# A change to a kernel

A Trainium2 kernel in raw Bass. Each change is traced through the code before it is run; then its result is given, and at the end why.

## The inputs

From the reference program:

~~~python
D_MODEL = 1024
BATCH = 1
SEQ = 2048
DEPTH = 1
CONV_WIDTH = 1024
CONV_KERNEL = 31
N_HEADS = 8
QK_NOPE_DIM = 128
QK_ROPE_DIM = 64
V_DIM = 128
Q_LORA_RANK = 256
KV_LORA_RANK = 256
ATTN_WIDTH = N_HEADS * V_DIM
ROPE_THETA = 10000.0
Q_BLOCK = 128
EPS = 1e-6
IN_SIZES = (
    CONV_WIDTH,
    CONV_WIDTH,
    CONV_WIDTH,
    Q_LORA_RANK,
    KV_LORA_RANK,
    QK_ROPE_DIM,
    ATTN_WIDTH,
    D_MODEL,
    D_MODEL,
)
IN_COLS = 3 * CONV_WIDTH + Q_LORA_RANK + KV_LORA_RANK + QK_ROPE_DIM + ATTN_WIDTH + 2 * D_MODEL
kernel_name = 'hybrid_conformer_mla_block'
_drawn_inputs = setup_inputs
def setup_inputs(seed: int = 0) -> dict:
    key = jax.random.key(seed)
    ks = jax.random.split(key, 24)
    f32 = jnp.float32
    def nrm(k, shape, fan_in, mult=1.0):
        return jax.random.normal(k, shape, f32) * (mult * fan_in ** -0.5)
    def gain(k, shape):
        return 1.0 + 0.02 * jax.random.normal(k, shape, f32)
    x = jax.random.normal(ks[0], (BATCH, SEQ, D_MODEL), f32)
    c = jax.random.normal(ks[1], (BATCH, D_MODEL), f32)
    offsets = jax.random.randint(ks[2], (BATCH, 1), 0, 2048, jnp.int32)
    positions = (offsets + jnp.arange(SEQ, dtype=jnp.int32)[None, :]).astype(jnp.int32)
    return {
        'x': x,
        'c': c,
        'positions': positions,
        'w_ada': nrm(ks[3], (DEPTH, D_MODEL, 3 * D_MODEL), D_MODEL, 0.5),
        'b_ada': 0.02 * jax.random.normal(ks[4], (DEPTH, 3 * D_MODEL), f32),
        'norm_w': gain(ks[5], (DEPTH, D_MODEL)),
        'w_in': nrm(ks[6], (DEPTH, D_MODEL, IN_COLS), D_MODEL),
        'conv_w': nrm(ks[7], (DEPTH, CONV_KERNEL, CONV_WIDTH), CONV_KERNEL),
        'conv_b': 0.02 * jax.random.normal(ks[8], (DEPTH, CONV_WIDTH), f32),
        'conv_ln_w': gain(ks[9], (DEPTH, CONV_WIDTH)),
        'conv_ln_b': 0.02 * jax.random.normal(ks[10], (DEPTH, CONV_WIDTH), f32),
        'w_conv_out': nrm(ks[11], (DEPTH, CONV_WIDTH, D_MODEL), CONV_WIDTH),
        'q_norm_w': gain(ks[12], (DEPTH, Q_LORA_RANK)),
        'w_uq': nrm(ks[13], (DEPTH, Q_LORA_RANK, N_HEADS * (QK_NOPE_DIM + QK_ROPE_DIM)), Q_LORA_RANK),
        'kv_norm_w': gain(ks[14], (DEPTH, KV_LORA_RANK)),
        'w_ukv': nrm(ks[15], (DEPTH, KV_LORA_RANK, N_HEADS * (QK_NOPE_DIM + V_DIM)), KV_LORA_RANK),
        'w_attn_out': nrm(ks[16], (DEPTH, ATTN_WIDTH, D_MODEL), ATTN_WIDTH),
        'w_out': nrm(ks[17], (DEPTH, D_MODEL, D_MODEL), D_MODEL),
        'final_norm_w': gain(ks[18], (D_MODEL,)),
    }
def setup_inputs(seed=0):
    import zlib
    import numpy as np
    out = dict(_drawn_inputs(seed))
    spreads = {}
    factors = {'b_ada': 8.0,
     'norm_w': 8.0,
     'conv_b': 28.959,
     'conv_ln_w': 39.264,
     'conv_ln_b': 39.882,
     'q_norm_w': 8.0,
     'w_uq': 5.661,
     'kv_norm_w': 8.0,
     'final_norm_w': 8.573}
    for name, (base, spread) in spreads.items():
        noise = np.random.default_rng([zlib.crc32(name.encode()), seed]).standard_normal(out[name].shape)
        drawn = base * np.exp(spread * noise) if base else spread * noise
        out[name] = __import__('jax').numpy.asarray(drawn.astype(out[name].dtype))
    for name, factor in factors.items():
        out[name] = (out[name] * factor).astype(out[name].dtype)
    return out
~~~

## The kernel

This version passes the check below. Parts that the changes do not touch are left out, as marked.

~~~python
from contextlib import ExitStack
import concourse.bass as bass
from concourse import mybir
ALU = mybir.AluOpType
ACT = mybir.ActivationFunctionType
AX = mybir.AxisListType
F32 = mybir.dt.float32
F32R = mybir.dt.float32r
BF16 = mybir.dt.bfloat16
I32 = mybir.dt.int32
P = 128
D = 1024
KT = D // P
S = 2048
TC = 512
NC_ = S // TC
TAPS = 31
H = 8
NOPE, ROPE, VD = 128, 64, 128
# ... lines 20 to 33 left out
R_C, R_NORM, R_BADA, R_CONVB, R_LNW, R_LNB, R_QN, R_KVN, R_END = 0, 8, 16, 40, 48, 56, 64, 66, 68
# ... lines 35 to 42 left out
        self.w_ada, self.b_ada, self.norm_w, self.w_in = ins["w_ada"], ins["b_ada"], ins["norm_w"], ins["w_in"]
# ... lines 44 to 50 left out
        self.gate_dram = dram("gate_dram", [P, D], F32)
        self.ckv_dram = dram("ckv_dram", [2, P, LT, S], F32)
        self.kr_dram = dram("kr_dram", [2, ROPE, S], F32)
        self.trig_dram = dram("trig_dram", [P, S], F32)
# ... lines 55 to 65 left out
        sb = lambda n, s, d: ctx.enter_context(nc.sbuf_tensor(n, s, d))
        self.ident = sb("ident", [P, P], F32)
        self.ident16 = sb("ident16", [P, P], BF16)
        self.mask = sb("mask", [P, P], BF16)
        self.mean_mat = sb("mean_mat", [P, P], F32)
        self.eps = sb("eps", [P, 1], F32)
        self.prm_t = sb("prm_t", [P, R_END], F32)
        self.taps_t = sb("taps_t", [P, KT * TAPS], F32)
        self.cact = sb("cact", [P, KT], F32)
def front_phase(k):
    nc = k.nc
    PRE = 5
    KINDS = ["glu", "val", "ga", "gb", "agate"]
# ... lines 79 to 84 left out
    PAD = TAPS - 1
# ... lines 86 to 92 left out
    GCOLS = 128
    N_GATE = D // GCOLS
# ... lines 95 to 105 left out
    ZW = TC
# ... lines 107 to 111 left out
    KH = KT // 2
# ... lines 113 to 117 left out
    KEY = PRE - 1
    KHALF = 2 * TC
    with ExitStack() as ctx:
        sb = lambda n, s, d: ctx.enter_context(nc.sbuf_tensor(n, s, d))
        sems = []
        def sem(name):
            sems.append(nc.alloc_semaphore(name))
            return sems[-1]
        raw = k.raw
        wada0 = sb("wada_gate", [P, KT, GCOLS], F32)
        w_hi = [sb(f"w_hi{i}", [P, KT, P], F32R) for i in range(2)]
        w_lo = [sb(f"w_lo{i}", [P, KT, P], F32R) for i in range(2)]
        u = sb("u", [P, PAD + S], F32)
        acc = sb("acc", [P, S], F32)
        sg = sb("sg", [P, S], F32)
        lat = sb("lat", [P, LT, S], F32)
        stage = lat[:, LT - 1, :].rearrange("p (c n) -> p c n", c=NC_)
        part = sb("part", [P, 2, LT, TC], F32)
# ... lines 136 to 156 stand in the diff
        z_rows = lambda h: slice(h % H * P, (h % H + 1) * P)
        z_cols = lambda h: slice(h // H * ZW, (h // H + 1) * ZW)
# ... lines 159 to 165 stand in the diff
        last_chunk = lambda half: [half[:, 2 * i:2 * i + 2, :] for i in range(QB)]
        x_at = (spare(u[:, PAD:]) + spare(acc[:]) + last_chunk(k.under_h[-1][0]) + last_chunk(k.under_h[-1][1]) + spare(sg[:])
                + spare(part[:].rearrange("p h t n -> p (h t n)")))
        ps_ada = ps[:, 3, 0:2 * KT]
        ps_par = ps[:, 7, :]
# ... lines 171 to 176 left out
        params_t = sem("params_t")
# ... lines 178 to 193 left out
        chunk_mm = sem("chunk_mm")
        chunk_out = sem("chunk_out")
        stored = sem("stored")
        val_used = sem("val_used")
# ... lines 198 to 211 left out
        trig_out = sem("trig_out")
# ... lines 213 to 216 left out
        inverted = sem("inverted")
        scaled = sem("lat_scaled")
        part_hi_done, part_lo_done = sem("part_hi_done"), sem("part_lo_done")
# ... lines 220 to 228 stand in the diff
        gate_step = sem("ada_gate_step")
        gate_begun = sem("ada_gate_begun")
        last_out = [sem(f"last_out{i}") for i in range(NC_)]
# ... lines 232 to 240 left out
        w_ada = k.w_ada.rearrange("o (t p) n -> p (o t) n", p=P)
# ... lines 242 to 244 left out
        def kind_of(tile):
            return TILES[tile - PRE] if tile >= PRE else ("key", 0) if tile == KEY else ("latent", tile)
        def mm_no(tile, c):
            if tile >= LAST:
                return LAST * NC_ + LAST_ORDER.index((tile, c)) + 1
# ... lines 250 to 252 left out
        def out_no(tile, c):
            if tile >= LAST:
                return outs_before(LAST) + LAST_ORDER.index((tile, c)) + 1
            return 2 * c + tile + 1 if tile < 2 else outs_before(tile) + c + 1
# ... lines 257 to 262 left out
        def copy_half(eng, copy, half):
            for j in range(TT):
# ... lines 265 to 268 left out
                copy(k.v_st[V_AT[q]][:, half * HH:(half + 1) * HH, r, :],
                     ps[:, V_BANKS[(j * 2 + half) % len(V_BANKS)], :].rearrange("p (h n) -> p h n", n=VD)).then_inc(
# ... lines 271 to 275 left out
        def bank(tile, c):
            return tile % 2 * NC_ + c
        with nc.Block() as block:
            @block.sync
            def _(sp):
                def row(r, n, src, landed):
                    sp.dma_start(prm[r:r + n, :], src.rearrange("o (t p) -> (o t) p", p=P)).then_inc(landed, 16)
# ... lines 283 to 285 left out
                def ada(j):
                    for kh in range(2):
                        sp.dma_start(wada_at[j][kh], w_ada[:, kh * KH:(kh + 1) * KH, chunk(j)]).then_inc(ada_in[j], 16)
                def tile_weights(tile):
                    slot = tile % 2
                    if tile == KEY:
                        for to, at, n in ((0, 0, ROPE), (ROPE, ROPE // 2, ROPE // 2), (ROPE + ROPE // 2, 0, ROPE // 2)):
                            sp.dma_start(raw[slot][:, :, to:to + n],
                                         w_in[:, :, C_KPE + at:C_KPE + at + n]).then_inc(raw_in[slot], 16)
                        return
                    kind, i = kind_of(tile)
                    col = PRE_COLS[tile] if tile < PRE else COLS[kind] + i * P
                    sp.dma_start(raw[slot][:], w_in[:, :, col:col + P]).then_inc(raw_in[slot], 16)
                def store_part(n):
                    a, c = divmod(n, NC_)
                    dst = k.ckv_dram[:, :, :, chunk(c)] if a else k.qlat_dram[c].rearrange("p h t n -> h p t n")
                    sp.wait_ge(part_hi_done, n + 1)
# ... lines 303 to 308 stand in the diff
                ada(1)
                for r in rows[1:]:
                    row(*r, params_in)
# ... lines 312 to 323 left out
                sp.dma_start(ang.bitcast(I32), k.positions.to_broadcast([P, S])).then_inc(pos_in, 16)
                sp.wait_ge(lo_made, 4)
                tile_weights(5)
                sp.wait_ge(trig_done, 2)
                sp.dma_start(k.trig_dram, ang).then_inc(trig_out, 16)
                store_part(0)
# ... lines 330 to 344 stand in the diff
                store_part(NC_ + 1)
                sp.wait_ge(kr_split, 2)
                sp.dma_start(k.kr_dram[1], ang[0:ROPE, :]).then_inc(kr_out, 16)
# ... lines 348 to 352 left out
                for tile in range(PRE + 2, LAST):
                    kind, i = kind_of(tile)
                    sp.wait_ge(lo_made, tile + 1)
                    tile_weights(tile + 2)
# ... lines 357 to 362 stand in the diff
                        sp.dma_start(k.conv_dram[(ready - 1) * P:ready * P, :], acc[:]).then_inc(conv_out, 16)
                def store_last(ns):
                    for n in ns:
                        tile, c = LAST_ORDER[n]
                        i = kind_of(tile)[1]
                        sp.wait_ge(chunk_out, out_no(tile, c))
                        sp.dma_start(k.bgate_dram[i * P:(i + 1) * P, chunk(c)], stage[:, n % NC_, :]).then_inc(
                            last_out[n % NC_], 16)
                def next_load(to, src):
                    sp.dma_start(to, src).then_inc(next_in, 16)
# ... lines 373 to 381 left out
                for part_no, to in ((0, k.ckv_hi), (1, k.ckv_lo)):
                    sp.dma_start(to[:].bitcast(F32), k.ckv_dram[part_no]).then_inc(ckv_in, 16)
                store_last((3, 4))
                sp.wait_ge(trig_out, 16)
                sp.wait_ge(chunk_mm, mm_no(LAST + 1, 1))
                for to, src in first_weights(k):
                    sp.dma_start(to, src).then_inc(head_in, 16)
                for c in range(2):
                    next_load(k.qlat[c][:].bitcast(F32), k.qlat_dram[c])
                next_load(k.trig[:], k.trig_dram)
                store_last((5, 6, 7))
                v_rows = k.v_dram.rearrange("(h p) j n -> p h j n", p=P)
                for q in range(TT // VB):
# ... lines 395 to 398 left out
                    if q == 0:
                        sp.wait_ge(kr_out, 32)
                        for part_no, to in ((0, k.kr_hi2), (1, k.kr_lo2)):
                            next_load(to[0:ROPE].bitcast(F32), k.kr_dram[part_no])
                            next_load(to[ROPE:P].bitcast(F32), k.kr_dram[part_no])
# ... lines 404 to 409 stand in the diff
                sp.wait_ge(next_in, 16 * 7)
                sp.wait_ge(v_out[0], 32)
                sp.wait_ge(v_out[1], 16)
            @block.scalar
            def _(act):
                def split_hi(tile):
# ... lines 416 to 420 left out
                    act.activation(weights(tile)[0][:], raw[tile % 2][:], ACT.Copy).then_inc(hi_made, 1)
                def square_x(i):
# ... lines 423 to 427 left out
                    if i % QB == QB - 1:
                        s = ss[:, g * QB:(g + 1) * QB]
                        act.wait_ge(sums_done, (g + 1) * QB)
                        act.activation(s, s, ACT.Sqrt, scale=1.0 / D, bias=k.eps[:]).then_inc(root_done, 1)
# ... lines 432 to 438 left out
                def evict(tile, c):
                    act.wait_ge(chunk_mm, mm_no(tile, c))
                    act.activation(lat[:, tile % LT, chunk(c)], ps[:, bank(tile, c), :], ACT.Copy).then_inc(chunk_out, 1)
                def square(n):
                    c = n % NC_
                    act.wait_ge(chunk_out, out_no(1 + 2 * (n // NC_), c))
# ... lines 445 to 451 left out
                def hi_of(n):
# ... lines 453 to 460 left out
                    act.activation(part_hi, lat[:, :, chunk(c)], ACT.Copy).then_inc(part_hi_done, 1)
# ... lines 462 to 464 left out
                act.activation(k.cact[:], ps_par[:, C_COL:C_COL + KT], ACT.Silu).then_inc(cact_done, 1)
# ... lines 466 to 489 left out
                act.activation(ang[0:ROPE, :], ang[0:ROPE, :], ACT.Sin, bias=halfpi[0:ROPE, :]).then_inc(trig_done, 1)
                act.activation(ang[ROPE:P, :], ang[ROPE:P, :], ACT.Sin, scale=freqs[ROPE:P, 1:2]).then_inc(trig_done, 1)
# ... lines 492 to 506 left out
                def ln_means():
                    for c in range(NC_):
                        act.wait_ge(ln_dev, c + 1)
                        act.activation(mean[:, chunk(c)], ps[:, NC_ + c, :], ACT.Copy, scale=float(KT)).then_inc(ln_mean, 1)
                        act.activation(sg[:, chunk(c)], sg[:, chunk(c)], ACT.Square).then_inc(ln_squared, 1)
                def ln_roots():
                    for c in range(NC_):
                        act.wait_ge(ln_var_mm, c + 1)
                        act.activation(spread[:, chunk(c)], ps[:, c, :], ACT.Sqrt, bias=k.eps[:]).then_inc(ln_root, 1)
                def silu(h):
                    i, s = h % H, h % Z_SLOTS
                    act.wait_ge(z_scaled, h + 1)
                    act.activation(z_conv[s], z_conv[s], ACT.Silu, scale=k.prm_t[:, R_LNW + i:R_LNW + i + 1],
                                   bias=k.prm_t[:, R_LNB + i:R_LNB + i + 1]).then_inc(z_silu, 1)
# ... lines 521 to 530 left out
                for tile in range(PRE, LAST):
                    kind, i = kind_of(tile)
                    for c in range(NC_):
# ... lines 534 to 547 stand in the diff
                            act.wait_ge(part_lo_out, 16 * NC_)
                            act.activation(kr_hi, ang[0:ROPE, :], ACT.Copy).then_inc(kr_split, 1)
                            hi_of(NC_)
# ... lines 551 to 558 left out
                    if tile == PRE:
# ... lines 560 to 565 left out
                for n in range(2 * NC_):
# ... lines 567 to 572 left out
                    act.activation(stage[:, n % NC_, :], ps[:, bank(tile, c), :], FUNC["bgate"]).then_inc(chunk_out, 1)
# ... lines 574 to 577 left out
                    if n == 2 * NC_ - 2:
                        for half in range(2):
                            act.wait_ge(wv_in[half], 16 * LT)
                            act.activation(k.wv_hi[half][:], wv_raw[half], ACT.Copy).then_inc(wv_hi_made, 1)
                        act.wait_ge(head_in, 16 * 4)
                        act.activation(k.wh[:], k.head_raw[:], ACT.Copy).then_inc(head_hi_made, 1)
                copy_half(act, lambda to, src: act.activation(to, src, ACT.Copy), 0)
            @block.gpsimd
            def _(pool):
                pool.memset(k.ident[:], 0.0).then_inc(consts, 1)
                pool.memset(k.mask[:], 0.0).then_inc(consts, 1)
                pool.memset(k.mean_mat[:], 1.0 / D).then_inc(consts, 1)
                pool.memset(k.eps[:], EPS).then_inc(consts, 1)
                pool.wait_ge(consts, 4)
                pool.affine_select(out=k.ident[:], in_=k.ident[:], compare_op=ALU.not_equal, fill=1.0, base=0,
# ... lines 593 to 596 left out
                pool.tensor_copy(k.ident16[:], k.ident[:]).then_inc(consts, 1)
                pool.memset(halfpi[:], TWO_PI / 4).then_inc(filled, 1)
                pool.memset(u[:, 0:PAD], 0.0).then_inc(filled, 1)
                def scale_x(g):
                    pool.wait_ge(rstd_done, g + 1)
                    for i in range(g * QB, (g + 1) * QB):
                        pool.tensor_scalar(x_at[i], x_at[i], ss[:, i:i + 1], 1.0,
                                           ALU.mult, ALU.mult).then_inc(x_scaled, 1)
                def split_lo(tile):
# ... lines 606 to 618 stand in the diff
                    if n:
                        pool.wait_ge(part_lo_out, 16 * n)
                    pool.tensor_tensor(part_lo, lat[:, :, chunk(c)], part_hi.bitcast(F32),
                                       ALU.subtract).then_inc(part_lo_done, 1)
                scale_x(0)
                split_lo(0)
                split_lo(1)
                for g in range(1, NC_):
# ... lines 627 to 642 stand in the diff
                split_lo(7)
                lo_of(NC_ + 2)
                lo_of(NC_ + 3)
# ... lines 646 to 651 left out
                for tile in range(PRE + 1, N_TILES):
                    if tile == TAIL + 2:
                        pool.wait_ge(conv_out, 16 * H)
                        pool.wait_ge(stored, last_store("agate"))
# ... lines 656 to 666 left out
            def _(dve):
# ... lines 668 to 672 left out
                for j in range(ADA_J):
# ... lines 674 to 688 left out
                    if j == 2:
                        dve.wait_ge(params_t, 2)
                        dve.tensor_copy(k.prm_t[:], ps_par[:, 0:R_END]).then_inc(params_sb, 1)
                        dve.tensor_copy(k.taps_t[:], ps_par[:, P:P + KT * TAPS]).then_inc(params_sb, 1)
                dve.wait_ge(params_sb, 2)
                dve.wait_ge(ada_mm, ADA_J)
                dve.scalar_tensor_tensor(shift[:], ps_ada[:, 0:KT], float(D), k.prm_t[:, R_BADA:R_BADA + KT],
                                         ALU.mult, ALU.add).then_inc(ada_vec, 1)
                dve.scalar_tensor_tensor(gain[:], ps_ada[:, KT:2 * KT], float(D),
                                         k.prm_t[:, R_BADA + KT:R_BADA + 2 * KT], ALU.mult, ALU.add).then_inc(ada_vec, 1)
# ... lines 699 to 701 left out
                dve.tensor_tensor(gain[:], gain[:], k.prm_t[:, R_NORM:R_NORM + KT], ALU.mult).then_inc(ada_vec, 1)
                for n in range(N_PIECE):
# ... lines 704 to 706 left out
                    dve.tensor_copy(hi, full[n % 2]).then_inc(h_hi_done, 1)
                    dve.wait_ge(h_hi_done, n + 1)
                    dve.tensor_tensor(lo, full[n % 2], hi.bitcast(F32), ALU.subtract).then_inc(h_lo_done, 1)
                    if n % QB == QB - 1 and n < TT - QB:
                        invert_x(n // QB + 1)
                def sum_squares(n):
                    dve.wait_ge(squared, n + 1)
                    dve.tensor_tensor(sq[:, n % 2, 0, :], sq[:, n % 2, 0, :], sq[:, n % 2, 1, :],
                                      ALU.add).then_inc(summed, 1)
# ... lines 716 to 720 left out
                for n, angle in enumerate([
                        lambda: dve.tensor_copy(ang, ang.bitcast(I32)),
                        lambda: dve.tensor_scalar(ang, ang, freqs[:, 0:1], None, ALU.mult),
                        lambda: dve.tensor_scalar(turns, ang, 1.0 / TWO_PI, MAGIC, ALU.mult, ALU.add),
                        lambda: dve.tensor_scalar(turns, turns, MAGIC, None, ALU.subtract),
                        lambda: dve.scalar_tensor_tensor(ang, turns, -C1, ang, ALU.mult, ALU.add),
                        lambda: dve.scalar_tensor_tensor(ang, turns, -C2, ang, ALU.mult, ALU.add),
                        lambda: dve.scalar_tensor_tensor(ang, turns, -C3, ang, ALU.mult, ALU.add),
                        lambda: dve.tensor_scalar(ang, ang, PI_BELOW, -PI_BELOW, ALU.min, ALU.max),
                        lambda: dve.scalar_tensor_tensor(cs, cs, -1.0, cs, ALU.mult, ALU.min)]):
# ... lines 731 to 733 left out
                def normalise(n):
# ... lines 735 to 738 left out
                    dve.reciprocal(root, root).then_inc(inverted, 1)
                    dve.wait_ge(inverted, n + 1)
                    for t in range(LT):
# ... lines 742 to 777 stand in the diff
                    banks = slice(2 * h, 2 * h + 2)
                    if h:
                        dve.wait_ge(kpe_step, 3)
                    dve.tensor_tensor(rope_tmp, ps[ROPE:P, banks, :].rearrange("p c n -> p (c n)"), ang[ROPE:P, cols],
                                      ALU.mult).then_inc(kpe_step, 1)
                    dve.tensor_tensor(ang[0:ROPE, cols], ps[0:ROPE, banks, :].rearrange("p c n -> p (c n)"),
                                      ang[0:ROPE, cols], ALU.mult).then_inc(kpe_step, 1)
                    dve.wait_ge(kpe_step, 3 * h + 2)
                    dve.sem_inc(kpe_read, 2)
                    dve.tensor_tensor(ang[0:ROPE, cols], ang[0:ROPE, cols], rope_tmp, ALU.add).then_inc(kpe_step, 1)
                normalise(NC_)
                dve.wait_ge(kr_split, 1)
                dve.tensor_tensor(ang[0:ROPE, :], ang[0:ROPE, :], kr_hi.bitcast(F32), ALU.subtract).then_inc(kr_split, 1)
# ... lines 791 to 796 left out
                def convolve(i):
                    for c in range(NC_):
                        dve.wait_ge(chunk_mm, mm_no(PRE + i * len(KINDS) + 1, c))
                        dve.wait_ge(chunk_out, out_no(PRE + i * len(KINDS), c))
                        if i and c == 0:
                            dve.wait_ge(stats_done, i)
                        dve.tensor_tensor(u[:, PAD + c * TC:PAD + (c + 1) * TC],
                                          ps[:, (PRE + i * len(KINDS) + 1) % 2 * NC_ + c, :], sg[:, chunk(c)],
                                          ALU.mult).then_inc(val_used, 1)
                    dve.wait_ge(val_used, (i + 1) * NC_)
# ... lines 807 to 809 left out
                    dve.tensor_scalar(acc[:], u[:, 0:S], tap(0), k.prm_t[:, R_CONVB + i:R_CONVB + i + 1],
                                      ALU.mult, ALU.add).then_inc(conv_tap, 1)
                    for n in range(1, TAPS):
                        dve.wait_ge(conv_tap, i * (TAPS - 1) + n)
                        dve.scalar_tensor_tensor(acc[:], u[:, n:n + S], tap(n), acc[:], ALU.mult,
                                                 ALU.add).then_inc(conv_tap if n < TAPS - 1 else conv_done, 1)
                def gather(i):
                    dve.wait_ge(conv_done, i + 1)
                    if i == 0:
                        dve.wait_ge(part_lo_done, 2 * NC_)
                        dve.tensor_copy(mean, acc[:]).then_inc(mean_step, 1)
# ... lines 821 to 823 left out
                    dve.tensor_tensor(dev, acc[:], mean, ALU.subtract).then_inc(dev_done, 1)
                    dve.wait_ge(dev_done, i)
                    dve.scalar_tensor_tensor(mean, dev, 1.0 / (i + 1), mean, ALU.mult, ALU.add).then_inc(mean_step, 1)
                    part_of = i / (i + 1)
                    if i == 1:
                        dve.wait_ge(part_hi_out, 16 * 2 * NC_)
                        dve.wait_ge(part_lo_out, 16 * 2 * NC_)
                        dve.scalar_tensor_tensor(spread, dev, part_of, dev, ALU.mult, ALU.mult).then_inc(stats_done, 1)
                        return
                    dve.wait_ge(mean_step, i + 1)
                    dve.scalar_tensor_tensor(dev, dev, part_of, dev, ALU.mult, ALU.mult).then_inc(dev_squared, 1)
                    dve.wait_ge(dev_squared, i - 1)
                    dve.tensor_tensor(spread, spread, dev, ALU.add).then_inc(stats_done, 1)
# ... lines 837 to 839 left out
                def normalise_z(h):
# ... lines 841 to 846 left out
                    dve.tensor_tensor(z_conv[s], z_conv[s], spread[:, z_cols(h)], ALU.mult).then_inc(z_scaled, 1)
                def gate_z(h):
                    s = h % Z_SLOTS
                    dve.wait_ge(z_silu, h + 1)
                    dve.tensor_tensor(z_conv[s], z_conv[s], z_gate[s], ALU.mult).then_inc(z_done, 1)
# ... lines 852 to 857 stand in the diff
                                             ALU.add).then_inc(ln_dev, 1)
                for c in range(NC_):
                    dve.wait_ge(ln_squared, c + 1)
                    dve.scalar_tensor_tensor(spread[:, chunk(c)], sg[:, chunk(c)], float(KT), spread[:, chunk(c)], ALU.mult,
                                             ALU.add).then_inc(ln_sum, 1)
# ... lines 863 to 876 left out
                copy_half(dve, lambda to, src: dve.tensor_copy(to, src), 1)
            @block.tensor
            def _(pe):
                def bank_free(tile, c):
                    kind, i = kind_of(tile)
                    if kind == "val":
                        pe.wait_ge(val_used, i * NC_ + c + 1)
                    elif kind == "key":
                        pe.wait_ge(kpe_read, c + 1)
                    else:
                        pe.wait_ge(chunk_out, out_no(tile, c))
# ... lines 888 to 894 left out
                def turn_x(n):
                    g, t = divmod(n, KT)
                    b = X_BANKS[g][t % 4]
                    if t == 0:
# ... lines 899 to 902 left out
                        if g >= 2:
                            pe.wait_ge(chunk_out, 2 * (g - 1))
# ... lines 905 to 907 left out
                    for j in range(QB):
                        at = x_at[g * QB + j][:, t // 4, t % 4 * P:(t % 4 + 1) * P]
                        mm = pe.transpose(ps[:, b, j * P:(j + 1) * P], at, k.ident[:])
# ... lines 911 to 913 left out
                pe.transpose(ps_par[:, C_COL:C_COL + KT], prm[R_C:R_C + KT, :],
                             k.ident[0:KT, 0:KT]).then_inc(c_turned, 1)
                ada_products(0)
                for n in range(AHEAD):
# ... lines 918 to 924 stand in the diff
                mm.then_inc(params_t, 1)
                ada_products(2)
                ada_products(3)
                pe.wait_ge(lo_made, 2)
                for n in range(N_PIECE):
                    g, t = divmod(n, KT)
                    pe.wait_ge(h_lo_done, n + 1)
                    for tile in range(2):
                        wh, wl = weights(tile)
                        mm = split3(pe, ps[:, bank(tile, g), :], wh[:, t, :], wl[:, t, :], k.h_hi[g][:, t, :],
# ... lines 935 to 943 left out
                def mean_of(n):
                    b = MEAN_BANK[n]
                    pe.wait_ge(summed, n + 1)
                    if n < NC_:
# ... lines 948 to 954 stand in the diff
                MEANS = {(2, 0): (0, 1), (3, 0): (2,), (3, 1): (3,), (5, 0): (4, 5), (6, 0): (6,), (6, 1): (7,)}
                ROOTS = {(3, c): c + 1 for c in range(NC_)}
                ROOTS.update({(5, 2): 5, (5, 3): 6, (6, 2): 7, (6, 3): 8})
                def ln_means():
                    pe.wait_ge(stats_done, H)
                    for c in range(NC_):
                        bank_free(TAIL, c)
                        pe.matmul(ps[:, NC_ + c, :], k.mean_mat[:], mean[:, chunk(c)], start=True, stop=True).then_inc(ln_mm, 1)
                def ln_variances():
                    for c in range(NC_):
                        bank_free(TAIL + 1, c)
                        pe.wait_ge(ln_sum, c + 1)
                        pe.matmul(ps[:, c, :], k.mean_mat[:], spread[:, chunk(c)], start=True,
                                  stop=True).then_inc(ln_var_mm, 1)
                def project(tile, c):
                    wh, wl = weights(tile)
                    for t in range(KT):
                        mm = split3(pe, ps[:, bank(tile, c), :], wh[:, t, :], wl[:, t, :], k.h_hi[c][:, t, :],
                                    k.h_lo[c][:, t, :], t == 0, t == KT - 1)
                    mm.then_inc(chunk_mm, 1)
                for tile in range(2, LAST):
                    pe.wait_ge(lo_made, tile + 1)
                    for c in range(NC_):
                        for n in MEANS.get((tile, c), ()):
# ... lines 979 to 998 stand in the diff
                            ln_variances()
                for n in range(2 * NC_):
# ... lines 1001 to 1003 left out
                    bank_free(tile - 2, c)
                    project(tile, c)
                pe.wait_ge(ckv_in, 32)
                for m in range(2 * TT):
# ... lines 1008 to 1010 left out
                    if m < len(V_BANKS):
                        pe.wait_ge(chunk_out, out_no(*LAST_ORDER[m]))
# ... lines 1013 to 1015 left out
                    for t in range(LT):
                        mm = split3(pe, ps[:, V_BANKS[m % len(V_BANKS)], :], k.ckv_hi[:, t, q], k.ckv_lo[:, t, q],
# ... lines 1018 to 1028 left out
def attention_phase(k):
# ... lines 1030 to 1033 left out
    RING = 5
    BLOCKS = [(g, b) for g in ORDER for b in range(QB)]
    TILES = [(g, j) for g in ORDER for j in range(QB * (g + 1))]
    N_CHUNK = sum(g + 1 for g, _ in BLOCKS)
# ... lines 1038 to 1111 left out
    with ExitStack() as ctx:
        sb = lambda n, s, d: ctx.enter_context(nc.sbuf_tensor(n, s, d))
        sem = lambda n: ctx.enter_context(nc.semaphore(n))
# ... lines 1115 to 1131 left out
        ps = ctx.enter_context(nc.psum_tensor("ps_ring", [P, RING, TC], F32))
# ... lines 1133 to 1191 left out
        with nc.Block() as block:
# ... lines 1193 to 1263 left out
            def _(pe):
# ... lines 1265 to 1270 left out
                def project(e, at, n, prol):
                    kind, c = e
                    use = N_CHUNK + n
                    bank = ps[:, use % RING, :]
# ... lines 1275 to 1327 left out
                def times_v(at, n):
                    g, j = TILES[n]
                    r = max(0, j - QB * g)
                    if j == 0:
                        pe.wait_ge(o_done, at.i * QB + (ORDER.index(g) + O_CREDIT))
# ... lines 1333 to 1359 left out
            def _(act):
                def run(ev, at, prol=False):
                    number = order_of(ev)
                    for kind, n in ev:
                        if kind == "W":
                            act.wait_ge(raw_in, at.i * (16 * N_RAW) + 32 * N_RAW)
                            act.wait_ge(proj_mm, at.i * N_PROJ + N_PROJ)
                            act.activation(wh[:], raw[:], ACT.Copy).then_inc(w_hi_made, 1)
                        elif kind in ("QN", "K"):
                            m = number[kind, n]
                            bank = ps[:, (N_CHUNK + m) % RING, :]
# ... lines 1371 to 1377 left out
                        elif kind == "OW":
                            act.wait_ge(next_w_in, 32)
                            act.activation(k.o_w0_hi[:], k.o_raw[0][:], ACT.Copy).then_inc(next_w_hi, 1)
                        elif kind == "OA":
                            act.wait_ge(next_a_in, 16)
                            act.activation(k.o_a0_hi[:, n, :], k.o_v[:, n, :], ACT.Copy).then_inc(next_a_hi, 1)
                        elif kind == "RH":
                            act.wait_ge(rope_sum, n + 1 if prol else at.i * NC_ + (NC_ + n + 1))
                            act.activation(qr[0:ROPE, n * TC:(n + 1) * TC], ra[n % 2][:], ACT.Copy).then_inc(rope_hi, 1)
                        elif kind == "VS":
                            i = at.i + 1 if n < 2 else at.i
                            act.wait_ge(v_in[n % 2], i * 32 + 16 * (n // 2 + 1))
                            if not prol:
                                act.wait_ge(pv_done, at.tile((TILES.index((2, n * QB + QB - 1)) + 1 if n < 2 else 0)
# ... lines 1392 to 1417 left out
            def _(dve):
                dve.sem_inc(t_lo, LO_CREDIT)
                dve.sem_inc(o_done, O_CREDIT)
                def run(ev, at, prol=False):
                    number = order_of(ev)
                    for kind, n in ev:
                        if kind in ("QN", "K"):
                            m = number[kind, n]
                            bank = ps[:, (N_CHUNK + m) % RING, :]
# ... lines 1427 to 1436 left out
                        elif kind == "RA":
                            m = number["QR", n]
                            bank = ps[:, (N_CHUNK + m) % RING, :]
# ... lines 1440 to 1459 left out
                        elif kind == "S":
                            g, b = BLOCKS[n]
                            for c in range(g + 1):
                                width = TC if c < g else (b + 1) * P
                                to = nmax[:, n, c:c + 1] if g else nbias[:, n:n + 1]
# ... lines 1465 to 1536 left out
def output_phase(k):
    nc = k.nc
    N = NC_
    BANKS = 6
# ... lines 1541 to 1548 left out
    with ExitStack() as ctx:
        sb = lambda n, s, d: ctx.enter_context(nc.sbuf_tensor(n, s, d))
        sem = lambda n: ctx.enter_context(nc.semaphore(n))
# ... lines 1552 to 1563 left out
        ps = ctx.enter_context(nc.psum_tensor("o_ps", [P, BANKS, TC], F32))
        gate_row, norm_row = (r[:].rearrange("p t n -> p (t n)") for r in raw)
# ... lines 1566 to 1804 left out
def build(nc, ins, out, phases=PHASES):
    with ExitStack() as ctx:
        k = Kernel(nc, ctx, ins, out)
        with ExitStack() as uctx:
# ... lines 1809 to 1811 left out
            uctx.enter_context(nc.sbuf_tensor("under_raw1", [P, KT, P], F32))
# ... lines 1813 to 1833 left out
        with ExitStack() as hctx:
# ... lines 1835 to 1837 left out
            k.raw = [hctx.enter_context(nc.sbuf_tensor(f"raw{i}", [P, KT, P], F32)) for i in range(2)]
            if "front" in phases:
                front_phase(k)
        with ExitStack() as actx:
            actx.enter_context(nc.sbuf_tensor("attn_begun", [P, ATTN_HELD], F32))
# ... lines 1843 to 1870 left out
~~~

## The check

Each version is built for the chip and then run in the instruction-level simulator with its race detector on. The run must end, and the outputs must be finite and agree with the reference within bounds. A version can fail by a data race, a semaphore race, a deadlock, NaN or inf, wrong values, a read of memory that it has not written, or a refusal by the build. The simulator fills memory that was never written with NaN and refuses most reads of bytes that still belong to an earlier tile. The race detector takes semaphore waits and drains, with what follows from them, as order. Queue order serves between TensorE's matmuls and transposes, except in the row-tile case below; on another engine it does not order a compute instruction's write after an earlier compute instruction's read, whatever the distance. It also counts as data races, when nothing orders them, two engines on one PSUM bank and 32-partition quadrant, reads included; two matmuls from different row tiles of one tiling mode into one bank and quadrant; and two Pool instructions in which different Q7 cores both read or both write the same 16 partitions, the cores being counted from each operand's start partition. A wait on an engine's compute instruction covers its earlier compute instructions. Most reads of SBUF or PSUM bytes last written under another tensor's name are refused, padding included.

## Change 1, to the kernel above

~~~diff
--- before.py
+++ after.py
@@ -136,21 +136,21 @@
         part_hi, part_lo = part[:, 0].bitcast(F32R), part[:, 1].bitcast(F32R)
         freqs = sb("freqs", [P, 2], F32)
         halfpi = sb("halfpi", [P, 1], F32)
-        prm = sb("prm", [R_END, P], F32)
+        gate_acc = sb("gate_acc", [P, GCOLS], F32)
+        prm = gate_acc[0:R_END]
         ss = sb("ss", [P, TT], F32)
         shift = sb("shift", [P, KT], F32)
         gain = sb("gain", [P, KT], F32)
         ps = ctx.enter_context(nc.psum_tensor("ps_proj", [P, 2 * NC_, TC], F32))
         ang, turns = u[:, PAD:], sg[:]
         sq = acc[:].rearrange("p (i t n) -> p i t n", i=2, t=LT)
-        wada = [wada0, ang[:, 0:KT * GCOLS].rearrange("p (t n) -> p t n", t=KT)]
-        gate_row, gate_acc = sg[:, 0:D], [sg[:, D + i * P:D + (i + 1) * P] for i in range(2)]
+        wada_flat = wada0[:].rearrange("p t n -> p (t n)")
         kr_hi = part[0:ROPE].rearrange("p h t n -> p (h t n)").bitcast(F32R)
-        rope_tmp = wada0[0:ROPE].rearrange("p t n -> p (t n)")
+        rope_tmp = wada_flat[0:ROPE]
         mean = lat[:, 0, :]
         spread = part[:].rearrange("p h t n -> p (h t n)")
         dev = u[:, PAD:]
-        z_buf = [b[:, n:n + ZW] for b in (u[:, PAD:], acc, sg, wada0[:].rearrange("p t n -> p (t n)"))
+        z_buf = [b[:, n:n + ZW] for b in (u[:, PAD:], acc, sg, wada_flat)
                  for n in range(0, b.shape[-1], ZW)]
         z_conv, z_gate = z_buf[:Z_SLOTS], z_buf[Z_SLOTS:]
         chunk = lambda c: slice(c * TC, (c + 1) * TC)
@@ -159,7 +159,7 @@
         taps = lat[0:TAPS, 0, 0:D]
         junk = lat[:, 0, D:D + TC].bitcast(BF16).rearrange("p (a n) -> p a n", a=2)
         ada_acc = [lat[:, 1, i * 2 * TC:(i + 1) * 2 * TC].rearrange("p (h n) -> p h n", h=2) for i in range(2)]
-        full = [wada0[:, i * KH:(i + 1) * KH, :].rearrange("p t n -> p (t n)") for i in range(2)]
+        full = [wada_flat[:, i * TC:(i + 1) * TC] for i in range(2)]
         wada_at = [[half[:, kh * KH:(kh + 1) * KH, :] for kh in range(2)] for c in (1, 2) for half in k.under_h[c]]
         two = lambda a: a.rearrange("p (a n) -> p a n", a=2)
         spare = lambda b: [two(b[:, i * D:(i + 1) * D]) for i in range(2)]
@@ -220,9 +220,7 @@
         part_hi_out, part_lo_out = sem("part_hi_out"), sem("part_lo_out")
         kpe_step, kpe_read = sem("kpe_step"), sem("kpe_read")
         kr_split, kr_out = sem("kr_split"), sem("kr_out")
-        gate_first_in = sem("gate_first_in")
-        wada_in = [sem(f"wada_gate_in{i}") for i in range(2)]
-        trig_back = sem("trig_back")
+        wada_in = sem("wada_gate_in")
         gate_mm = sem("gate_mm")
         gate_read = sem("gate_read")
         gate_out = sem("gate_out")
@@ -303,6 +301,12 @@
                     sp.dma_start(dst[0], part_hi.bitcast(F32)).then_inc(part_hi_out, 16)
                     sp.wait_ge(part_lo_done, n + 1)
                     sp.dma_start(dst[1], part_lo.bitcast(F32)).then_inc(part_lo_out, 16)
+                def gate_load(n):
+                    if n:
+                        sp.wait_ge(gate_step, KT * n)
+                    if n == 1:
+                        sp.wait_ge(kpe_step, 6)
+                    sp.dma_start(wada0[:], w_ada[:, :, 2 * D + n * GCOLS:2 * D + (n + 1) * GCOLS]).then_inc(wada_in, 16)
                 row(*rows[0], c_in)
                 load_x(0)
                 ada(0)
@@ -330,15 +334,12 @@
                 store_part(1)
                 sp.wait_ge(chunk_mm, 3 * NC_)
                 tile_weights(KEY)
-                sp.dma_start(wada[0][:], w_ada[:, :, 2 * D:2 * D + GCOLS]).then_inc(gate_first_in, 16)
+                gate_load(0)
                 store_part(2)
                 store_part(3)
                 for tile in (6, 7):
                     sp.wait_ge(lo_made, tile - 1)
                     tile_weights(tile)
-                sp.wait_ge(gate_read, N_GATE)
-                sp.dma_start(k.gate_dram, gate_row).then_inc(gate_out, 16)
-                sp.dma_start(ang, k.trig_dram).then_inc(trig_back, 16)
                 sp.wait_ge(kr_split, 1)
                 sp.dma_start(k.kr_dram[0], kr_hi.bitcast(F32)).then_inc(kr_out, 16)
                 store_part(NC_)
@@ -357,6 +358,12 @@
                     if kind in OUTS:
                         sp.wait_ge(chunk_out, outs_before(tile) + NC_)
                         sp.dma_start(OUTS[kind][i * P:(i + 1) * P, :], lat[:, LT - 1, :]).then_inc(stored, 16)
+                    if kind == "gb" and i + 1 < N_GATE:
+                        gate_load(i + 1)
+                    n = len(range(KINDS.index("agate"), tile - PRE, len(KINDS)))
+                    if n and (tile - PRE) % len(KINDS) == 0 and n <= N_GATE:
+                        sp.wait_ge(gate_read, n)
+                        sp.dma_start(k.gate_dram[:, (n - 1) * GCOLS:n * GCOLS], gate_acc[:]).then_inc(gate_out, 16)
                     ready = i if kind == "val" and i else H if tile == TAIL + 1 else 0
                     if ready:
                         sp.wait_ge(conv_done, ready)
@@ -404,6 +411,7 @@
                 for s in range(Z_SLOTS):
                     sp.wait_ge(z_out[s], 16 * len(range(s, N_Z, Z_SLOTS)))
                 sp.wait_ge(conv_out, 16 * H)
+                sp.wait_ge(gate_out, 16 * N_GATE)
                 sp.wait_ge(stored, 16 * (1 + stores_before(LAST)))
                 for n in range(NC_):
                     sp.wait_ge(last_out[n], 32)
@@ -534,14 +542,15 @@
                         if kind != "val":
                             act.wait_ge(chunk_mm, mm_no(tile, c))
                             dst = sg[:, chunk(c)] if kind == "glu" else stage[:, c, :]
-                            if c == 0 and kind == "glu":
-                                if i:
-                                    act.wait_ge(val_used, i * NC_)
-                                else:
-                                    act.wait_ge(gate_out, 16)
+                            if c == 0 and kind == "glu" and i:
+                                act.wait_ge(val_used, i * NC_)
                             if c == 0 and kind in OUTS:
                                 act.wait_ge(stored, 16 * (1 + stores_before(tile)))
                             act.activation(dst, ps[:, bank(tile, c), :], FUNC[kind]).then_inc(chunk_out, 1)
+                        if kind == "agate" and c == 2:
+                            act.wait_ge(gate_mm, i + 1)
+                            act.activation(gate_acc[:], ps[:, bank(tile - 1, 0), 0:GCOLS], ACT.Copy,
+                                           scale=float(D)).then_inc(gate_read, 1)
                         if tile == PRE and c == 1:
                             act.wait_ge(kpe_step, 6)
                             act.wait_ge(part_hi_out, 16 * NC_)
@@ -606,13 +615,6 @@
                     pool.wait_ge(hi_made, tile + 1)
                     pool.tensor_tensor(weights(tile)[1][:], raw[tile % 2][:], weights(tile)[0][:].bitcast(F32),
                                        ALU.subtract).then_inc(lo_made, 1)
-                def gate_piece(n):
-                    if n >= 2:
-                        pool.wait_ge(gate_step, KT * (n - 1))
-                    else:
-                        pool.wait_ge(trig_out, 16)
-                    pool.dma_start(wada[n % 2][:], w_ada[:, :, 2 * D + n * GCOLS:2 * D + (n + 1) * GCOLS]).then_inc(
-                        wada_in[n % 2], 16)
                 def lo_of(n):
                     c = n % NC_
                     pool.wait_ge(part_hi_done, n + 1)
@@ -627,16 +629,10 @@
                     scale_x(g)
                 split_lo(2)
                 split_lo(3)
-                lo_of(0)
-                gate_piece(1)
-                for c in range(1, NC_):
+                for c in range(NC_):
                     lo_of(c)
                 split_lo(KEY)
-                gate_piece(2)
-                gate_piece(3)
                 split_lo(5)
-                for n in range(4, N_GATE):
-                    gate_piece(n)
                 split_lo(6)
                 lo_of(NC_)
                 lo_of(NC_ + 1)
@@ -742,36 +738,28 @@
                         ins = dve.scalar_tensor_tensor(x[:, t, :], x[:, t, :], k.prm_t[:, NORM[a] + t:NORM[a] + t + 1],
                                                        root, ALU.mult, ALU.mult)
                     ins.then_inc(scaled, 1)
-                def gate_read_out(pair):
-                    dve.wait_ge(gate_mm, 2 * pair + 2)
-                    dve.tensor_scalar(gate_row[:, pair * 2 * GCOLS:(pair + 1) * 2 * GCOLS], ps[:, NC_ + pair, 0:2 * GCOLS],
-                                      float(D), None, ALU.mult).then_inc(gate_read, 2)
                 for c in range(NC_):
                     normalise(c)
                     if c + 2 < NC_:
                         sum_squares(c + 2)
-                for n in range(N_GATE):
+                def gate_piece(n):
+                    to = gate_acc[:]
+                    if n:
+                        dve.wait_ge(gate_out, 16 * n)
                     b = R_BADA + 2 * KT + n
-                    if n >= 2:
-                        dve.wait_ge(gate_mm, n - 1)
-                    dve.tensor_scalar(gate_acc[n % 2], k.ident[:], k.prm_t[:, b:b + 1], None,
-                                      ALU.mult).then_inc(gate_begun, 1)
+                    dve.tensor_scalar(to, k.ident[:], k.prm_t[:, b:b + 1], None, ALU.mult).then_inc(gate_begun, 1)
                     dve.wait_ge(gate_begun, n + 1)
-                    if n:
-                        dve.wait_ge(wada_in[n % 2], 16 * (n // 2 + n % 2))
-                    else:
-                        dve.wait_ge(gate_first_in, 16)
+                    dve.wait_ge(wada_in, 16 * (n + 1))
                     for t in range(KT):
-                        if t or n:
+                        if t:
                             dve.wait_ge(gate_step, KT * n + t)
-                        dve.scalar_tensor_tensor(gate_acc[n % 2], wada[n % 2][:, t, :], k.cact[:, t:t + 1], gate_acc[n % 2],
-                                                 ALU.mult, ALU.add).then_inc(gate_step, 1)
-                    if n and n % 2 == 0:
-                        gate_read_out(n // 2 - 1)
-                gate_read_out(N_GATE // 2 - 1)
+                        dve.scalar_tensor_tensor(to, wada0[:, t, :], k.cact[:, t:t + 1], to, ALU.mult,
+                                                 ALU.add).then_inc(gate_step, 1)
+                gate_piece(0)
                 sum_squares(NC_)
                 sum_squares(NC_ + 1)
-                dve.wait_ge(trig_back, 16)
+                dve.wait_ge(trig_out, 16)
+                dve.wait_ge(gate_step, KT)
                 dve.wait_ge(chunk_mm, mm_no(KEY, NC_ - 1))
                 for h in range(2):
                     cols = slice(h * KHALF, (h + 1) * KHALF)
@@ -852,6 +840,8 @@
                 for i in range(H):
                     convolve(i)
                     gather(i)
+                    if i + 1 < N_GATE:
+                        gate_piece(i + 1)
                 for c in range(NC_):
                     dve.wait_ge(ln_mm, c + 1)
                     dve.scalar_tensor_tensor(sg[:, chunk(c)], ps[:, NC_ + c, :], -float(KT), mean[:, chunk(c)], ALU.mult,
@@ -918,7 +908,7 @@
                     turn_x(n)
                 ada_products(1)
                 pe.wait_ge(params_in, 16 * len(rows))
-                pe.transpose(ps_par[:, 0:R_END], prm[:], k.ident[0:R_END, 0:R_END]).then_inc(params_t, 1)
+                pe.transpose(ps_par[:, 0:R_END], prm, k.ident[0:R_END, 0:R_END]).then_inc(params_t, 1)
                 for t in range(KT):
                     mm = pe.transpose(ps_par[:, P + t * TAPS:P + (t + 1) * TAPS], taps[:, t * P:(t + 1) * P],
                                       k.ident[0:TAPS, 0:TAPS])
@@ -948,7 +938,6 @@
                         pe.wait_ge(chunk_out, out_no(1, n))
                     elif n < NC_ + 2:
                         pe.wait_ge(chunk_out, out_no(3, b - NC_))
-                        pe.wait_ge(gate_read, N_GATE)
                     else:
                         pe.wait_ge(kpe_read, NC_)
                     pe.matmul(ps[:, b, :], k.mean_mat[:], sq[:, n % 2, 0, :], start=True, stop=True).then_inc(mean_mm, 1)
@@ -979,20 +968,20 @@
                             mean_of(n)
                         if (tile, c) in ROOTS:
                             pe.wait_ge(rooted, ROOTS[tile, c])
-                        if tile == KEY + 1:
-                            pe.wait_ge(gate_read, 2 * (c + 1))
+                        if c == 0 and tile - 1 >= PRE and kind_of(tile - 1)[0] == "agate":
+                            pe.wait_ge(gate_read, kind_of(tile - 1)[1] + 1)
                         bank_free(tile - 2, c)
                         if tile == TAIL + 2:
                             pe.wait_ge(ln_mean, c + 1)
                         if tile == TAIL + 3:
                             pe.wait_ge(ln_root, c + 1)
                         project(tile, c)
-                        if tile == KEY:
-                            for n in (2 * c, 2 * c + 1):
-                                pe.wait_ge(gate_step, KT * (n + 1))
-                                pe.wait_ge(chunk_out, out_no(3, c))
-                                pe.matmul(ps[:, NC_ + c, n % 2 * GCOLS:(n % 2 + 1) * GCOLS], k.mean_mat[:], gate_acc[n % 2],
-                                          start=True, stop=True).then_inc(gate_mm, 1)
+                        if tile >= PRE and kind_of(tile)[0] == "agate" and c == 1:
+                            n = kind_of(tile)[1]
+                            pe.wait_ge(gate_step, KT * (n + 1))
+                            bank_free(tile - 1, 0)
+                            pe.matmul(ps[:, bank(tile - 1, 0), 0:GCOLS], k.mean_mat[:], gate_acc[:], start=True,
+                                      stop=True).then_inc(gate_mm, 1)
                         if tile == TAIL + 1 and c == 1:
                             ln_means()
                         if tile == TAIL + 2 and c == 1:
~~~

### Trace

1. The hunks, in order.
 - Tensors: `prm` [R_END,P] becomes rows 0:68 of a new `gate_acc` [P,128] F32. `wada` pair, `gate_row` and the old `gate_acc` pair (in `sg`) go. `wada_flat` renames `wada0`. `rope_tmp`, `z_buf` and `full` are respelled.
 - Semaphores: `gate_first_in`, the `wada_in` pair and `trig_back` go; one `wada_in` stays.
 - SP: `gate_load(n)` is added. The single `gate_dram` store and the reload of `ang` go. Per-piece loads and stores enter the tile loop, with a final wait on `gate_out` 128.
 - ACT: the `gate_out` wait before the first `glu` goes; a `gate_acc` eviction is added at `agate`, c == 2.
 - Pool: its gate loads and their waits go.
 - DVE: piece 0 stays early, pieces 1..7 follow `gather(0..6)`. `trig_back` is replaced by `trig_out` and `gate_step`.
 - PE: gate matmuls move from the KEY tile to `agate` tiles, in `bank(tile - 1, 0)`; waits in `mean_of` and at tile 5 change.

2. Numbers. KT = 8, GCOLS = 128, N_GATE = 8. From `PRE + i * len(KINDS) + 1` for `val`, group i has glu 5+5i, val 6+5i, ga 7+5i, gb 8+5i, agate 9+5i; the definition of `TILES` is left out, and this reading follows the printed indices. The groups end at tile 44. TAIL = 45 fits `ln_means` using banks 4..7.

3. Aliases. `full[i]` was four rows of 128, elements 512i..512i+511; `wada_flat[:, i*TC:(i+1)*TC]` names the same. `prm` took 512 B per partition and `gate_acc` takes 512 B, so space is unchanged. Does DVE overwrite `prm` while PE still reads it? DVE passed `dve.wait_ge(params_t, 2)` before `gate_piece(0)`, and PE's earlier transpose of the `c` rows precedes that. The first `tensor_scalar` writes all 128 rows under the same name, so rows 68..127 are never read unwritten.

4. `wada0` piece 0. SP loads it after `chunk_mm` 12, which PE reaches only after its `h_lo_done` waits, so the reads of `full` are over. DVE waits `wada_in` 16, accumulates 8 steps, and before `rope_tmp` waits `gate_step` KT. `gate_load(1)` waits `gate_step` 8 and `kpe_step` 6; `kpe_step` rises 3 per half, and its sixth increment is the last read of `rope_tmp`. The reuse is ordered.

5. `ang`. It used to be overwritten by a weight piece and reloaded. Now it keeps cos/sin. DVE's in-place write needs SP's store to have finished reading: `dve.wait_ge(trig_out, 16)`. That store follows `trig_done` 2, so DVE's read also follows ACT's Sin writes. Nothing else printed writes `ang` in between.

6. `sg` without the `gate_out` wait. Can ACT's `glu` 0 overwrite something DVE still reads there, such as `turns`? ACT waits for chunk_mm of tile 5, c 0. PE issues `mean_of(4)` before that chunk, waiting on `summed` 5, and `sum_squares(NC_)` stands after `gate_piece(0)` on DVE. A wait on that covers all earlier DVE work, angles and `normalise(0..3)` included. Closed on every schedule.

7. PE waits removed. `mean_of(4)` and `(5)` use banks b >= 4; the gate matmuls that sat there are gone, and `chunk_out` of tile 3 still frees them. Tile 5's `gate_read` wait guarded the same vanished data; `bank_free(3, c)` and `ROOTS` at c = 2, 3 remain.

8. New PSUM use. Group 0: agate tile 9, c == 1; gate matmul into bank(8,0) = 0 after `bank_free(8, 0)`. ACT reads it after `gate_mm` 1 and raises `gate_read` 1. PE's next use of bank 0 is tile 10, c 0, whose added wait is `gate_read` 1. Does DVE still read bank 0 for val tile 6? Tile 8 c 0 already waited `val_used`, so no. Last group: tile 44 writes bank(43,0) = 4; tile 45 c 0 waits `gate_read` 8, before `ln_means` touches those banks. Meanwhile PE's agate c 2, 3 lie in the other four banks.

9. The `gate_acc` cycle for n = 1. DVE waits `gate_out` 16, writes ident*bias, waits `gate_begun` 2 and `wada_in` 32, then runs steps to `gate_step` 16. PE at tile 14 waits 16, reads, gives `gate_mm` 2. ACT overwrites `gate_acc`, gives `gate_read` 2. SP stores columns 128:256. Every write follows the previous reader. The missing t = 0 wait is covered by `gate_begun`.

10. Store count. At tile 10, `len(range(4, 5, 5))` = 1; at 25, range(4,20,5) gives 4; at 45, range(4,40,5) gives 8; at 50 the count is 9, rejected by `n <= N_GATE`. Eight stores give 128, as the tail wait asks. Loads: gb i = 0..6 loads pieces 1..7, so `wada_in` reaches 128, matching piece 7.

11. Semaphore races. Load n+1 is issued only after `gate_step` 8(n+1), which follows DVE's wait for load n. Store n+1 follows `gate_read`, which depends through DVE on `gate_out` 16n. No two DMAs share an in-flight semaphore, which answers the warning in the Trainium skill's DMA page.

12. Deadlock, group i = 3. PE tile 24 needs piece 3. DVE needs `gather(2)`, the store at SP tile 20 and the load at SP tile 18. The load needs `gate_step` 24, piece 2, whose own needs are SP tiles 13 and 15. The store needs `gate_read` 3 from ACT at tile 19. SP at 21 waits `conv_done` 3, which precedes piece 3 on DVE. SP at 22 issues weights 24 and at 23 waits piece 3, already fed. All dependencies run to lower tiles. Omitted ACT lines place `split_hi`; its exact slot cannot be checked, though tile 24's weights do not depend on PE passing tile 24.

13. Late use of `wada0` as z slots. Pool waits `conv_out` 16*H, which follows `conv_done` 8, after DVE's `gate_piece(7)`. The omitted z loads are not traced line by line, but that wait orders them if they follow it.

14. Values. mean_mat 1/1024 times scale 1024 gives the column sums, bias on the diagonal, the same arithmetic as before. Copy with a float scale on ACT already appears in `ln_means`. `gate_acc` is F32 SBUF, legal for matmul, ACT and DMA. Pool lost only its gate loads and their waits; `lo_of` keeps its own `part_hi_done` and `part_lo_out` waits.

15. Weighing: no fault follows from the printed lines. The riskiest new access is the gate matmul borrowing bank(gb,0); `pe.wait_ge(gate_read, kind_of(tile - 1)[1] + 1)` closes it on one side and `bank_free(tile - 1, 0)` on the other. The dropped `sg` wait is held by `summed`. What remains uncertain is the omitted ACT and z lines. The version is expected to pass.

Verdict before the run: it passes the check (chance of passing: 88 in 100).

### Result

The version passed the check. It also gave the right result on a Trainium2 chip.

## Why change 1 passed

A near version failed with a data race:

~~~text
RaceCondition: Single-core race (core 0)
WRITE(wada_gate) without proper synchronization with prior op READ(wada_gate) which is DVE instruction #140, but this WRITE is only synchronized with DVE instructions through #139.
[cut]
~~~

From that version to this one:

~~~diff
--- before.py
+++ after.py
@@ -760,4 +760,5 @@
                 sum_squares(NC_ + 1)
                 dve.wait_ge(trig_out, 16)
+                dve.wait_ge(gate_step, KT)
                 dve.wait_ge(chunk_mm, mm_no(KEY, NC_ - 1))
                 for h in range(2):
~~~

The easiest place to break was `wada0`. `rope_tmp = wada_flat[0:ROPE]` shares its bytes with the weight piece that `gate_piece(0)` reads in eight steps. The last read, at t = 7, waits only for `gate_step` 7 and itself raises the count to 8. Soon after it, on the same engine, `dve.tensor_tensor(rope_tmp, ...)` writes those bytes.

The check's rule decides this: outside TensorE, queue order does not order a compute instruction's write after an earlier compute instruction's read. Neither `trig_out` nor the KEY tile's `chunk_mm` depends on that last read. The added `dve.wait_ge(gate_step, KT)` does.

The near version lacks only this line. Its message reports a WRITE of `wada_gate` against READ #140, synchronized only through #139. The writer is not named. Likely it is the first `rope_tmp` write, with #140 the t = 7 step and #139 the t = 6 step, which the t = 7 wait had covered. In the passing kernel before the change, pieces 1 to 7 and their `gate_step` waits followed piece 0 and gave this order.

The next reuse, `gate_load(1)`, waits for `gate_step` 8 and `kpe_step` 6.

The trace in hindsight. The forecast was right. Step 4 closed the deciding place by quoting the `gate_step` KT wait before `rope_tmp`. It did not say that this is a same-engine write after read which queue order leaves open, and step 15 ranked the borrowed PSUM bank as riskier. The counts in steps 8, 10 and 12 recompute: banks 0 and 4, eight stores, loads for pieces 1 to 7, and piece 3 fed by SP tiles 18 and 20. Step 2 inferred the tile order and TAIL = 45 without the `TILES` definition; step 12 left the place of `split_hi` open, and step 13 the z loads. The pass settles these doubts for the simulator, and the chip run gave the right result.

To carry over. When a change removes later loop trips whose waits had covered the last read of a buffer, check that the next write under an alias of that buffer, even on the same VectorE queue, comes after a wait for the increment of the last read or of a later compute instruction of its engine, or after an explicit drain.
